# A change to a kernel

A Trainium2 kernel in raw Bass. Each change is traced through the code before it is run; then its result is given, and at the end why.

## The inputs

From the reference program:

~~~python
D_MODEL = 1024
BATCH = 1
SEQ = 512
DEPTH = 2
ROPE_THETA = 10000.0
QBLOCK = 128
NORM_EPS = 1e-6
NEG_INF = -1e30
MLA_HEADS = 8
MLA_Q_LORA = 384
MLA_KV_LORA = 256
MLA_NOPE = 64
MLA_ROPE = 32
MLA_V = 64
SWA_HEADS = 8
SWA_KV_HEADS = 2
SWA_HD = 64
SWA_WINDOW = 128
DIFF_HEADS = 4
DIFF_HD = 64
FOX_HEADS = 8
FOX_HD = 64
FORGET_BIAS_MEAN = 3.0
EVEN_WIDTH = MLA_HEADS * MLA_V + SWA_HEADS * SWA_HD
ODD_WIDTH = DIFF_HEADS * 2 * DIFF_HD + FOX_HEADS * FOX_HD
EVEN_SPLITS = [MLA_Q_LORA, MLA_KV_LORA, MLA_ROPE, SWA_HEADS * SWA_HD,
               SWA_KV_HEADS * SWA_HD, SWA_KV_HEADS * SWA_HD, EVEN_WIDTH]
ODD_SPLITS = [DIFF_HEADS * 2 * DIFF_HD, DIFF_HEADS * 2 * DIFF_HD, DIFF_HEADS * 2 * DIFF_HD,
              FOX_HEADS * FOX_HD, FOX_HEADS * FOX_HD, FOX_HEADS * FOX_HD, FOX_HEADS, ODD_WIDTH]
EVEN_IN = sum(EVEN_SPLITS)
ODD_IN = sum(ODD_SPLITS)
DEPTH_2 = 1
HEAD_DIM = D_MODEL // 16
NSA_HEADS = 6
NSA_KV_GROUPS = 2
CMP_BLOCK = 32
CMP_STRIDE = 16
def setup_inputs(seed=0):
    out = dict(first_inputs(seed))
    for name, value in second_inputs(seed + 1).items():
        if name != "x":
            out[name + "_2"] = value
    return out
def setup_inputs(seed=0):
    import zlib
    import numpy as np
    out = dict(_drawn_inputs(seed))
    spreads = {}
    factors = {'b_ada': 2.783,
     'g_pre': 4.689,
     'g_post': 5.957,
     'ev_q_norm': 8.0,
     'ev_kv_norm': 8.0,
     'ev_sinks': 8.0,
     'od_subln': 8.0,
     'cmp_pos_2': 8.0,
     'w_ck1_2': 4.346,
     'w_ck2_2': 4.326,
     'hg_norm_w_2': 5.814,
     'rel_bias_2': 4.435}
    for name, (base, spread) in spreads.items():
        noise = np.random.default_rng([zlib.crc32(name.encode()), seed]).standard_normal(out[name].shape)
        drawn = base * np.exp(spread * noise) if base else spread * noise
        out[name] = jnp.asarray(drawn.astype(out[name].dtype))
    for name, factor in factors.items():
        out[name] = (out[name] * factor).astype(out[name].dtype)
    return out
~~~

## The kernel

This version passes the check below. Parts that the changes do not touch are left out, as marked.

~~~python
from contextlib import ExitStack
import math
import numpy as np
import concourse.bass as bass
from concourse import mybir
F32 = mybir.dt.float32
ALU = mybir.AluOpType
ACT = mybir.ActivationFunctionType
AX = mybir.AxisListType
P = 128
D = 1024
S = 512
T = S // P
KT = D // P
NEG = -1e30
QL, KVL, RD = 384, 256, 32
NH = 8
MN = 64
MQ = MN + RD
DH = 4
# ... lines 21 to 70 left out
def finish_tile(L, i):
    return [("mT", L, i, 0), ("mT", L, i, 1), ("y", L, i, 0), ("y", L, i, 1)]
def next_input(L, i):
    return [("hT", L, i, 0), ("hT", L, i, 1)]
def strip_sum(chunk_):
    return ("adag", chunk_[0], chunk_[1] - 4) if chunk_[1] >= 4 else ("adac", *chunk_)
STRIP_CHUNKS = [(0, 4), (1, 0), (0, 5), (1, 1), (1, 2), (1, 4), (1, 3), (1, 5)]
GATES = [("gate0", 1, 0), ("gate0", 0, 1), ("gate0", 1, 1), ("gate0", 0, 2), ("gate0", 1, 2), ("gate0", 0, 3),
         ("gate0", 1, 3)]
FILLERS = [
    [(("w", "gate0", 0), []), (("w", "gate0", 1), [])]
    + [(("ada", *STRIP_CHUNKS[0]), [("adas", *STRIP_CHUNKS[0])])]
    + [part for now, then, gate in zip(STRIP_CHUNKS, STRIP_CHUNKS[1:], GATES) for part in
       ((("w",) + gate[:-1], [gate]), (("ada", *then), [("adas", *then)]), (("w",) + gate[:-1], [strip_sum(now)]))]
    + [
       (("wo", 0, 0), []),
       (("wo", 0, 1), finish_tile(0, 0)[:3] + [strip_sum((1, 5))] + finish_tile(0, 0)[3:] + finish_tile(0, 1)
        + next_input(1, 0) + finish_tile(0, 2) + next_input(1, 1))],
    [(("w", "gate1", 0), [("gate1", 0, i) for i in range(2, T)]),
     (("w", "ff"), [("ff",)]),
     (("w", "fq"), [("fq", m) for m in range(4)]),
     (("w", "fk"), [("fk", m) for m in range(4)]),
     (("w", "fv"), [("fv", i) for i in range(T)]),
     (("w", "gate1", 1), [("gate1", 1, i) for i in range(T)]),
     (("wo", 1, 0), []),
     (("wo", 1, 1), finish_tile(1, 0) + finish_tile(1, 1) + next_input(2, 0) + finish_tile(1, 2))],
    [(("w", "nz"), [("nz", i) for i in range(1, T)]),
     (("w", "sbqk"), [("sbq", 0), ("sbq", 1), ("sbk", 0), ("sbk", 1)]),
     (("w", "sbvz"), [("sbvz", i) for i in range(T)]),
     (("w", "hf"), [("hf", m) for m in range(3)]),
     (("w", "hz"), [("hz", i) for i in range(T)]),
     (("w", "hq"), [("hq", m) for m in range(3)]),
     (("w", "hi"), [("hi", i) for i in range(T)])],
# ... lines 104 to 112 stand in the diff
    for n, steps in SPREAD[L]:
        mine, names = names[:n], names[n:]
        ends, total = [], 0
        for t in mine:
            total += UNITS.get(t[0], KT)
            ends.append((total, t))
        at = 0
        for k in range(1, steps + 1):
            upto = total * k // steps
            counts.append(upto - at)
            done.append([t for e, t in ends if at < e <= upto])
            at = upto
    assert not names
    return counts, done
def pr_plan():
    jobs, chunks = [], []
    def chunk(name, names):
        if name not in chunks:
            chunks.append(name)
        jobs.extend(names)
        chunk_end[name] = len(jobs)
    chunk_end = {}
    def transposes(name):
        jobs.extend((name, i) for i in range(T))
    def last_tile(L):
        jobs.extend(finish_tile(L, T - 1))
        chunk_end[("wo", L, 0)] = chunk_end[("wo", L, 1)] = len(jobs)
        for i in LEFT[L]:
# ... lines 141 to 145 left out
    for c in range(4):
        if c == 3:
            jobs.extend(("hT", 0, k) for k in range(HT_FIRST))
        chunk(("ada", 0, c), [("adas", 0, c)])
        jobs.append(("adac", 0, c))
    jobs.extend(("hT", 0, k) for k in range(HT_FIRST, KT))
# ... lines 152 to 194 left out
    for c in range(T + 1):
        if c < T - 1:
            jobs.append(("kbT", c))
        if c:
            jobs.extend([("mT", 2, c - 1, 0), ("mT", 2, c - 1, 1), ("y", 2, c - 1, 0), ("y", 2, c - 1, 1)])
# ... lines 200 to 203 left out
def attention_plan(L):
# ... lines 205 to 208 left out
    elif L == 1:
        groups += [("dif", i, [[("dif", 2 * h, i), ("dif", 2 * h + 1, i)] for h in range(DH)]) for i in range(T)]
        groups += [("fox", i, [[("fox", h, i)] for h in range(NH)]) for i in range(T)]
    else:
        for i in range(T):
            groups += [(kind, i, [[(kind, h, i)] for h in range(NSH)]) for kind in ("cmp", "sel", "win")]
# ... lines 215 to 235 left out
NP = 4
HG_EARLY = (78, 84)
# ... lines 238 to 240 left out
def two_block_kernel(nc, A, C, out):
# ... lines 242 to 246 left out
    for name in jobs:
        few = name in beside or name[0] in ("kbT", "st") or name[:2] in (("mT", 2), ("y", 2))
# ... lines 249 to 253 left out
    with ExitStack() as ctx:
# ... lines 255 to 266 left out
        OB = [bank(f"OB{i}") for i in range(2)]
# ... lines 268 to 270 left out
        hT = sb("hT", [P, KT, S])
# ... lines 272 to 306 left out
        lam = sb("lam", [P, 8])
        subln = sb("subln", [P, 2 * MN])
        rsum = sb("rsum", [P, 16, NH])
# ... lines 310 to 312 left out
        fr = sb("fr", [P, 16])
# ... lines 314 to 331 left out
        a1 = carve([("dqT", (DH, S), P), ("dkT", (DH, S), P), ("dV", (T, 512), P),
                    ("fqT", (NH, S), MN + 2), ("fkT", (NH, S), MN + 2), ("fV", (T, 512), P)])
        a2 = carve([("nqT", (3, S), P), ("ksT", (S,), P), ("kwT", (S,), P), ("vs", (T, P), P),
# ... lines 335 to 338 left out
                    ("cmpok", (T, NC), P), ("hk", (NG * NC,), P), ("hv", (NG * NC,), P),
# ... lines 340 to 375 left out
        pb = stage[:, 1024:3072].rearrange("p (b n) -> p b n", b=NP)
# ... lines 377 to 425 left out
        p_done = sem("p_done")
        post = sem("post")
# ... lines 428 to 445 left out
        plan = [attention_plan(L) for L in range(3)]
        s_no, v_no, g_no, last_v = {}, {}, {}, {}
        s_units, v_units = [], []
        for L in range(3):
            for g, (kind, i, vus) in enumerate(plan[L]):
                for j, sus in enumerate(vus):
                    v_no[L, g, j] = len(v_units)
                    for su in sus:
                        s_no[su] = len(s_units)
                        s_units.append((L, g, su, len(v_units)))
                    v_units.append((L, g, j, sus))
                g_no[L, g] = len(g_no)
                last_v[L, g] = len(v_units) - 1
        post_no = {}
        for v, e in enumerate(v_units):
            if e[3][0][0] in ("dif", "cmp"):
                post_no[v] = len(post_no)
        def steps(L):
            mine = [v for v, e in enumerate(v_units) if e[0] == L]
            s_all = [s for s, e in enumerate(s_units) if e[0] == L]
            nxt = s_all[0]
            for v in mine:
                need = s_no[v_units[v][3][-1]]
# ... lines 469 to 471 left out
                yield v, v_units[v], new
        def score_operands(su):
            kind, h, i = su
            q = slice(i * P, i * P + P)
            nk = (i + 1) * P
            tail = slice(S - nk, S)
            if kind == "mla":
                return a0["mqT"][:, h, q], a0["mkT"][:, h, 0:nk], causal[:, tail], MQ ** -0.5, nk
            if kind == "swa":
                r, j = 64 * (h // 4), h % 4
                k0 = max(i - 1, 0) * P
                return (a0["sqT"][r:r + 64, j, q], a0["skT"][r:r + 64, k0:nk],
                        window[:, 256 - (nk - k0):256], MN ** -0.5, nk - k0)
            if kind == "dif":
                r = 64 * (h % 2)
                return (a1["dqT"][r:r + 64, h // 2, q], a1["dkT"][r:r + 64, h // 2, 0:nk],
                        causal[:, tail], MN ** -0.5, nk)
            if kind == "fox":
                return a1["fqT"][:, h, q], a1["fkT"][:, h, 0:nk], causal[:, tail], 1.0, nk
            r, m = 64 * (h // HPG), h % HPG
            if kind == "cmp":
                return a2["nqT"][r:r + 64, m, q], a2["kcT"][r:r + 64, 0:blocks_seen(i)], a2["B"][:, h, S - nk + CB - 1::CS], 1.0, blocks_seen(i)
            if kind in ("sel", "win"):
                k = a2["ksT" if kind == "sel" else "kwT"]
                return a2["nqT"][r:r + 64, m, q], k[r:r + 64, 0:nk], a2["B"][:, h, tail], 1.0, nk
            r = 64 * (h % 2)
            return a2["sbq"][r:r + 64, h // 2, q], a2["sbk"][r:r + 64, h // 2, 0:nk], causal[:, tail], 1.0, nk
        def value_blocks(su):
# ... lines 500 to 505 left out
            if kind == "dif":
# ... lines 507 to 509 left out
            if kind == "cmp":
# ... lines 511 to 538 left out
        def chunk_parts(name):
# ... lines 540 to 556 left out
            at = {"cq": (ev, 0, 384), "ckv": (ev, 384, 288), "sq": (ev, 672, 512), "skv": (ev, 1184, 256),
                  "kvc": (w2, 384, 512), "kw": (w2, 896, 274), "nz": (w2, 1170, 384),
                  "sbqk": (w2, 1554, 512), "sbvz": (w2, 2066, 512), "hq": (w2, 2578, 384),
                  "hf": (w2, 2962, 384), "hi": (w2, 3346, 384), "hz": (w2, 3730, 384)}
# ... lines 561 to 569 left out
        schedule = [filler_schedule(L) for L in range(3)]
# ... lines 571 to 586 left out
        def _(sp):
            for n, c in enumerate(chunks):
# ... lines 589 to 610 left out
                if c == ("w", "kw"):
                    sp.wait_ge(rep_out, 16)
                    sp.wait_ge(ob_free, g_no[1, len(plan[1]) - 1] + 1)
# ... lines 614 to 620 left out
        def _(pe):
# ... lines 622 to 636 left out
            def token_major(name, W, i, c0, n, src=hT, K=KT):
# ... lines 638 to 640 left out
            def feature_major(name, W, c0, m=P):
                b = begin(name)
                contract(b[0:m, :], lambda k: W[:, k, c0:c0 + m], lambda k: hT[:, k, :], KT).then_inc(pr_done, 1)
# ... lines 644 to 648 left out
            FEATURE = {"fq": P, "fk": P, "ff": NH, "sbq": P, "sbk": P, "hf": P, "hq": P}
# ... lines 650 to 655 left out
            def mixed_ready(L, i):
                for g in range(2):
                    freed(pe, ("mT", L, i, g))
            def input_ready(L, i):
                for g in range(2):
                    freed(pe, ("hT", L, i, g))
            def tile_matmuls(name):
                kind = name[0]
                if kind in ("mT", "hT"):
                    L, i, g = name[1:]
                    if kind == "mT" and g == 0:
                        pe.wait_ge(ob_free, g_no[L, 2 * i + 1 if L == 0 else T + i] + 1)
                    if kind == "hT":
                        ready_input(L, i)
                    rows_ = x if name[:2] == ("hT", 2) else tok
# ... lines 671 to 678 left out
                if kind == "adac":
                    freed(pe, ("adas", *name[1:]))
                    sums = strip_sums[STRIP_CHUNKS.index(name[1:]) % 2]
# ... lines 682 to 686 left out
                if kind == "adag":
                    freed(pe, ("adas", name[1], name[2] + 4))
                    sums = strip_sums[STRIP_CHUNKS.index((name[1], name[2] + 4)) % 2]
# ... lines 690 to 704 left out
                for k in range(KT):
                    w = W[:, k, :]
                    if kind in FEATURE:
                        m = name[1] if len(name) > 1 else 0
                        c0 = (m + 2 * (kind == "sbk")) * P
                        dst, l, r = b[0:FEATURE[kind], :], w[:, c0:c0 + FEATURE[kind]], hT[:, k, :]
                    else:
                        n, i = WIDTH.get(kind, 512), name[2] if kind == "y" else name[-1]
                        dst, l, r = b[:, 0:n], hT[:, k, i * P:i * P + P], w[:, 0:n]
# ... lines 714 to 720 left out
            def make_hT(upto=KT, first=0):
                for k in range(first, upto):
                    if k == 0:
                        pe.wait_ge(xn_s, T)
                    transposes(("hT", 0, k), [tok[:, i, k * P:k * P + P] for i in range(T)])
                if upto == KT:
                    drained(pe, ("hT", 0, KT - 1))
            def attention(L):
                def values(v):
                    L_, g, j, sus = v_units[v]
                    su = sus[-1]
                    ob = OB[g_no[L, g] % 2]
                    if j == 0 and g_no[L, g] >= 2:
                        pe.wait_ge(ob_free, g_no[L, g] - 1)
                    pe.wait_ge(pt_ev[v % 2], v // 2 + 1)
                    blocks = value_blocks(su)
                    w = 128 if su[0] == "dif" else 64
                    h = su[1] // 2 if su[0] == "dif" else su[1]
                    for n, vb in enumerate(blocks):
                        rows_ = blocks_seen(su[2]) if su[0] == "cmp" else P
# ... lines 741 to 744 left out
                counts, _ = schedule[L]
                fill = (None for _, tiles in FILLERS[L] for t in tiles for _ in tile_matmuls(t))
                def filler(n):
                    for _ in range(n):
                        next(fill)
                for r, (v, (_, g, j, sus), new) in enumerate(steps(L)):
                    for s in new:
# ... lines 752 to 758 left out
                        q, k, _, _, n = score_operands(s_units[s][2])
# ... lines 760 to 762 left out
                    su = sus[-1]
                    s = s_no[su]
                    if su[0] in ("dif", "cmp"):
                        pe.wait_ge(post, post_no[v] + 1)
                    else:
                        pe.wait_ge(p_done, s + 1)
                    if v >= 2:
                        pe.wait_ge(pt_ev[v % 2], v // 2)
                    n = score_operands(su)[4]
                    nb = -(-n // P)
                    for b in range(nb):
                        w = min(P, n - b * P)
                        tr = pe.transpose(PT[v % 2][0:w, b * P:b * P + P], pb[:, s % NP, b * P:b * P + w],
# ... lines 776 to 782 left out
            def output_tile(i):
                for g in range(2):
                    b = begin(("mT", 2, i, g))
# ... lines 786 to 793 left out
                drained(pe, ("mT", 2, i, 1))
                for h in range(2):
                    W = weights(("wo", 2, h))
                    b = begin(("y", 2, i, h))
                    for k in range(KT):
                        mm = pe.matmul(b[:, :], hT[:, k, i * P:i * P + P], W[:, k, :], start=(k == 0), stop=(k == KT - 1))
# ... lines 800 to 802 left out
            def last_tile(L):
                pe.wait_ge(ob_free, g_no[L, len(plan[L]) - 1] + 1)
                pe.wait_ge(masked, sum(e[0] <= L for e in s_units))
                for r in range(2):
                    pe.wait_ge(pt_ev[r], (sum(e[0] <= L for e in v_units) + 1 - r) // 2)
# ... lines 808 to 930 left out
            pe.wait_ge(ob_free, len(g_no))
            pe.wait_ge(masked, len(s_units))
            for r in range(2):
                pe.wait_ge(pt_ev[r], (len(v_units) + 1 - r) // 2)
            for c in range(T):
# ... lines 936 to 977 left out
                def feed(k):
                    for _ in range(OUT_SPREAD[k]):
                        next(beside_it, None)
# ... lines 981 to 1002 left out
        def _(act):
            seen = Ticks()
            def link(ins):
                n = seen.next("act_seq")
                ins.then_inc(act_seq, 1)
                act.wait_ge(act_seq, n)
            def give(ins, s, value):
                ins.then_inc(s, 1)
                act.wait_ge(s, value)
            def release(ins, name):
                p = prn[name]
                give(ins, pr_free[bank_of[p]], nth[p])
            def hear(s, key):
                act.wait_ge(s, seen.next(key))
            def say(ins, s, key):
                give(ins, s, seen.next(key))
            def copy(dst, src, scale=1.0):
                return act.activation(dst, src, ACT.Copy, scale=scale)
            def rsqrt(n=1):
                hear(rs_v, "rs_v")
                link(act.activation(rr[:, 0:n], rv[:, 0:n], ACT.Ln))
                say(act.activation(rr[:, 0:n], rr[:, 0:n], ACT.Exp, scale=-0.5), rs_e, "rs_e")
            def token_square(name, n):
                b = take(act, name)
                say(act.activation(t1[:, 0:n], b[:, 0:n], ACT.Square, accum_out=ss[:, 0:1]), sq_s, "sq_s")
                rsqrt()
# ... lines 1029 to 1038 left out
            def hT_even():
                act.wait_ge(mod_s, 1)
                for k in range(0, KT, 2):
                    b = take(act, ("hT", 0, k))
                    release(act.activation(hT[:, k, :], b[:, :], ACT.Identity, scale=acol[:, k:k + 1],
                                           bias=modc[:, k:k + 1]), ("hT", 0, k))
            def input_half(L, i):
# ... lines 1046 to 1048 left out
                b = take(act, ("hT", L, i, 0))
                if L == 2:
                    ins = copy(hT[:, 0:4, t], heads(b[:, :]))
                else:
                    for k in range(4):
                        ins = act.activation(hT[:, k, t], b[:, k * P:k * P + P], ACT.Identity, scale=acol[:, k:k + 1],
# ... lines 1055 to 1057 left out
                release(ins, ("hT", L, i, 0))
            def mixed_half(L, i):
                b = take(act, ("mT", L, i, 0))
                release(copy(hT[:, 0:4, i * P:i * P + P], heads(b[:, :])), ("mT", L, i, 0))
# ... lines 1062 to 1073 left out
            def tile_done(name):
                kind = name[0]
                if kind in ("gate0", "gate1"):
                    exp_neg(name, 512)
                elif kind in ("nz", "hz"):
                    exp_neg(name, 384)
                elif kind == "sbvz":
                    exp_neg(name, 256)
                elif kind == "ff":
                    act.wait_ge(ff_b, 1)
                    link(act.activation(d2[0:NH, :], d2[0:NH, :], ACT.Exp))
                    say(act.activation(d2[0:NH, :], d2[0:NH, :], ACT.Ln, bias=1.0), ff_a, "ff_a")
                    act.wait_ge(frow_s, 1)
                    act.wait_ge(pool_seq, 4)
                    for h in range(NH):
                        act.dma_start(a1["fqT"][MN + 1:MN + 2, h, :], frow[h:h + 1, :]).then_inc(frow_in, 16)
                        act.dma_start(a1["fkT"][MN:MN + 1, h, :], nfrow[h:h + 1, :]).then_inc(frow_in, 16)
                elif kind == "fq":
                    m = name[1]
                    b = take(act, name)
                    link(copy(a1["fqT"][0:MN, 2 * m, :], b[0:MN, :], MN ** -0.5))
                    release(copy(a1["fqT"][0:MN, 2 * m + 1, :], b[MN:P, :], MN ** -0.5), name)
                elif kind in ("sbq", "sbk"):
                    b = take(act, name)
                    release(copy(a2[kind][:, name[1], :], b[:, :], MN ** -0.5 if kind == "sbq" else 1.0), name)
                elif kind == "hq":
                    b = take(act, name)
                    release(copy(a2["hq"][:, name[1], :], b[:, :]), name)
                elif kind == "hf":
                    chains.append(forget_tile(name[1]))
                elif kind == "mT" and name[3] == 0:
                    mixed_half(*name[1:3])
                elif kind == "hT" and name[3] == 0:
                    input_half(*name[1:3])
                elif kind == "y" and name[3] == 0:
                    result_half(*name[1:3])
                elif kind == "y":
                    chains.append(residual_chain(*name[1:3]))
            chains = []
            def forget_tile(m):
                key, u = a2["key"][:, m, :], a2["b"][:, m, :]
                b = take(act, ("hf", m))
                release(copy(a2["hq"][:, m, :], b[:, :]), ("hf", m))
                yield
                for n in range(2):
                    hear(hg_b, "hg_b")
                    if n == 0:
                        link(act.activation(key, key, ACT.Exp))
                    link(act.activation(u, u, ACT.Exp))
                    say(act.activation(u, u, ACT.Ln, bias=1.0), hg_a, "hg_a")
                    yield
            def attention(L):
                pending = []
                def stick_tail():
                    if pending:
                        s = pending.pop()
# ... lines 1130 to 1136 stand in the diff
                        c = su[1]
                        row = g_no[L, sg] % 16
                        if su[0] != "sb":
                            stick_tail()
                        act.wait_ge(masked, s + 1)
                        if s >= NP:
                            act.wait_ge(pt_done, s_units[s - NP][3] + 1)
                        if su[0] == "sb":
                            t = (t1, t2)[s % 2][:, 0:n]
                            link(act.activation(t, zm[:, s % 2, 0:n], ACT.Abs))
                            link(act.activation(t, t, ACT.Exp, scale=-1.0))
                            say(act.activation(t, t, ACT.Ln, bias=1.0), sb_l, "sb_l")
                            stick_tail()
                            pending.append(s)
                            continue
                        give(act.activation(pb[:, s % NP, 0:n], zm[:, s % 2, 0:n], ACT.Exp,
                                            bias=nmax[:, row, c:c + 1], scale=-1.0,
                                            accum_out=rsum[:, row, c:c + 1]), p_done, s + 1)
                        if su[0] == "swa":
                            link(act.activation(esink[:, row, c:c + 1], sink[:, 0, c:c + 1], ACT.Exp,
# ... lines 1157 to 1179 stand in the diff
                link(act.activation(Y[c % 2], Y[c % 2], ACT.Exp))
                link(act.activation(kb[c % 2], kb[c % 2], ACT.Exp))
                link(act.activation(qb[c % 2], a2["b"][:, :, t], ACT.Exp))
                if c >= 2:
                    act.wait_ge(pr_free[bank_of[prn["st", c - 2]]], nth[prn["st", c - 2]])
                give(act.activation(dec[c % 2], a2["b"][:, :, c * P + P - 1:c * P + P], ACT.Exp), ye_s, c + 1)
            def output_tile(i):
                drained(act, ("y", 2, i, 1))
                yb = ybuf2[:, i % 2, :]
                say(act.activation(tok[:, i, :], yb, ACT.Copy, accum_out=ss[:, 0:1]), sq_s, "sq_s")
                hear(mean_s, "mean_s")
                say(act.activation(tok[:, i, :], yb, ACT.Square, bias=lam[:, 7:8], accum_out=ss[:, 0:1]), sq_s, "sq_s")
                rsqrt()
            def last_tile(L):
                i = T - 1
                mixed_half(L, i)
                for chain in chains:
                    for _ in chain:
                        pass
                result_half(L, i)
                for n in LEFT[L]:
                    input_half(L + 1, n)
                freed(act, ("y", L, i, 1))
                say(act.activation(stage[:, 0:D], tok[:, i, :], ACT.Square, accum_out=ss[:, 0:1]), sq_s, "sq_s")
                rsqrt()
                if L == 0:
                    rsqrt()
            nc.scalar.preload_act_table_set("natural_log_exp_and_others")
# ... lines 1208 to 1228 left out
            rsqrt(T)
# ... lines 1230 to 1263 left out
            tile_done(("gate0", 0, 0))
# ... lines 1265 to 1276 left out
            say(act.activation(lam[:, 2:4], lam[:, 0:2], ACT.Exp), lam_b, "lam_b")
            tile_done(("gate1", 0, 0))
            tile_done(("gate1", 0, 1))
            attention(1)
            act.wait_ge(ob_free, g_no[1, len(plan[1]) - 1] + 1)
            act.dma_start(a2["ck2"], A["w_ck2_2"][0]).then_inc(l2_in, 16)
            act.dma_start(a2["cv2"], A["w_cv2_2"][0]).then_inc(l2_in, 16)
            act.dma_start(a2["cmpok"], C["cmp_ok"].rearrange("(i p) n -> p i n", p=P)).then_inc(l2_in, 16)
# ... lines 1285 to 1316 left out
            tile_done(("nz", 0))
            attention(2)
            act.wait_ge(ob_free, g_no[2, len(plan[2]) - 1] + 1)
            act.dma_start(lng, rows(A["ln_g_2"], D)).then_inc(ln_in, 16)
            act.dma_start(lnb, rows(A["ln_b_2"], D)).then_inc(ln_in, 16)
            for c in range(T + 1):
# ... lines 1323 to 1327 left out
                if c:
                    b = take(act, ("mT", 2, c - 1, 0))
                    release(copy(hT[:, 0:4, (c - 1) * P:c * P], heads(b[:, :])), ("mT", 2, c - 1, 0))
                if 1 <= c < T - 1:
                    exponentials(c + 1)
                if c >= 2:
                    output_tile(c - 2)
                if c < T:
                    rsqrt(HGH)
            output_tile(T - 1)
        @block.gpsimd
        def _(pool):
            seen = Ticks()
            def own(ins):
                n = seen.next("pool_own")
# ... lines 1343 to 1347 left out
            pool.wait_ge(pv_done, last_v[0, len(plan[0]) - 1] + 1)
# ... lines 1349 to 1351 left out
            def tt(dst, a, b, op):
                return pool.tensor_tensor(dst, a, b, op)
# ... lines 1354 to 1390 left out
            nsa = [g for g, e in enumerate(plan[2]) if e[0] != "sb"][-1]
            pool.wait_ge(hgf, 3)
            pool.wait_ge(pv_done, last_v[2, nsa] + 1)
            pool.wait_ge(masked, s_no["sb", 0, 0])
# ... lines 1395 to 1408 left out
        def _(dve):
            seen = Ticks()
            def link(ins):
                n = seen.next("dve_seq")
                ins.then_inc(dve_seq, 1)
                dve.wait_ge(dve_seq, n)
            def give(ins, s, value):
                ins.then_inc(s, 1)
                dve.wait_ge(s, value)
            def release(ins, name):
                p = prn[name]
                give(ins, pr_free[bank_of[p]], nth[p])
            def hear(s, key):
                dve.wait_ge(s, seen.next(key))
            def say(ins, s, key):
                give(ins, s, seen.next(key))
            def tt(dst, a, b, op):
                return dve.tensor_tensor(dst, a, b, op)
# ... lines 1427 to 1430 left out
            def stt(dst, a, s, b, op0, op1):
                return dve.scalar_tensor_tensor(out=dst, in0=a, scalar=s, in1=b, op0=op0, op1=op1)
            def rsqrt(src, n, width, eps):
                say(ts(rv[:, 0:n], src, 1.0 / width, ALU.mult, eps, ALU.add), rs_v, "rs_v")
                newton(n)
# ... lines 1436 to 1445 left out
            def normalise(L):
                rsqrt(lam_ss[:, 0:T], T, D, EPS)
                for i in range(T):
                    say(ts(tok[:, i, :], x[:, i, :], rr[:, i:i + 1], ALU.mult), xn_s, "xn_s")
            def normalise_tile(i):
                rsqrt(lam_ss[:, i:i + 1], 1, D, EPS)
                say(ts(tok[:, i, :], x[:, i, :], rr[:, 0:1], ALU.mult), xn_s, "xn_s")
            def mixed_half(L, i):
                b = take(dve, ("mT", L, i, 1))
                release(dve.tensor_copy(hT[:, 4:8, i * P:i * P + P], b[:, :].rearrange("p (j t) -> p j t", j=4)),
                        ("mT", L, i, 1))
# ... lines 1457 to 1459 left out
            def input_half(L, i):
                t = slice(i * P, i * P + P)
                b = take(dve, ("hT", L, i, 1))
                if L == 2:
                    ins = dve.tensor_copy(hT[:, 4:8, t], b[:, :].rearrange("p (j t) -> p j t", j=4))
                else:
                    for k in range(4, KT):
                        ins = ts(hT[:, k, t], b[:, (k - 4) * P:(k - 3) * P], acol[:, k:k + 1], ALU.mult,
# ... lines 1468 to 1470 left out
                release(ins, ("hT", L, i, 1))
# ... lines 1472 to 1477 left out
            def residual_chain(L, i):
# ... lines 1479 to 1490 left out
                link(stt(yb, yb, rr[:, c], grows[L][:, :], ALU.mult, ALU.mult))
# ... lines 1492 to 1501 left out
            def modulation(L, c):
                b = take(dve, ("adac", L, c))
                if c == 0 and L:
                    drained(dve, ("hT", L - 1, KT - 1))
                release(tt(modc[:, 4 * c:4 * c + 4], b[:, 0:4], bcol[:, L, 4 * c:4 * c + 4], ALU.add),
                        ("adac", L, c))
                if c == 3:
                    say(stt(acol[:, :], modc[:, 8:16], 1.0, gpre[:, L, :], ALU.add, ALU.mult), mod_s, "mod_s")
            def hT_odd():
                for k in range(1, KT, 2):
                    b = take(dve, ("hT", 0, k))
                    release(ts(hT[:, k, :], b[:, :], acol[:, k:k + 1], ALU.mult, modc[:, k:k + 1], ALU.add),
                            ("hT", 0, k))
# ... lines 1515 to 1522 left out
            def norm_tile(name, i, width, dst):
                b = take(dve, name)
                hear(sq_s, "sq_s")
                rsqrt(ss[:, 0:1], 1, width, EPS)
# ... lines 1527 to 1529 left out
            chains = []
# ... lines 1531 to 1539 left out
            def finish_gates():
                for name, dst, z, t in late:
                    hear(sil_s, "sil_s")
                    release(tt(dst, z, t, ALU.mult), name)
                late.clear()
            def tile_done(name):
# ... lines 1546 to 1550 left out
                elif kind == "adas":
                    b = take(dve, name)
                    release(dve.tensor_copy(strip_sums[STRIP_CHUNKS.index(name[1:]) % 2], b[:, :]), name)
# ... lines 1554 to 1563 left out
                elif kind == "ff":
                    b = take(dve, name)
                    link(ts(d1[0:NH, :], b[0:NH, :], fbias[:, 0:1], ALU.add))
                    say(stt(d2[0:NH, :], d1[0:NH, :], -1.0, d1[0:NH, :], ALU.mult, ALU.min), ff_b, "ff_b")
                    hear(ff_a, "ff_a")
                    link(stt(d3[0:NH, :], d1[0:NH, :], 0.0, d2[0:NH, :], ALU.min, ALU.subtract))
# ... lines 1570 to 1589 left out
                elif kind == "hf":
                    chains.append(forget_tile(i))
                    next(chains[-1])
                elif kind == "mT" and i == 1:
                    mixed_half(*name[1:3])
                elif kind == "hT" and i == 1:
                    input_half(*name[1:3])
                elif kind == "y" and i == 1:
                    result_half(*name[1:3])
                    chains.append(residual_chain(*name[1:3]))
                    next(chains[-1])
            def forget_tile(m):
                f, key, u, v = a2["hq"][:, m, :], a2["key"][:, m, :], a2["b"][:, m, :], a2["hgt"][:, 0:S]
                yield
                drained(dve, ("hf", m))
                link(ts(key, f, CLAMP, ALU.min))
                say(stt(u, f, -1.0, f, ALU.mult, ALU.min), hg_b, "hg_b")
# ... lines 1607 to 1609 left out
                link(dve.reciprocal(key, key))
                link(stt(v, f, 0.0, u, ALU.min, ALU.subtract))
                link(ts(d3[:, :], v, -1.0, ALU.mult, LOG_FLOOR, ALU.add))
                say(stt(u, v, LOG_FLOOR, d3[:, :], ALU.subtract, ALU.min), hg_b, "hg_b")
                yield
                hear(hg_a, "hg_a")
                link(stt(d3[:, :], v, LOG_FLOOR, u, ALU.max, ALU.add))
# ... lines 1617 to 1621 left out
                give(ins, hgf, m + 1)
            late_group = []
            def finish_group(L, g, part=0):
                kind, i, vus = plan[L][g]
                no = g_no[L, g]
                dve.wait_ge(pv_done, last_v[L, g] + 1)
                ob, row = OB[no % 2], no % 16
                if kind in ("mla", "swa", "fox"):
                    den = rsum[:, row, :]
                    if kind == "swa":
                        link(tt(fr[:, 0:NH], den, esink[:, row, :], ALU.add))
                        den = fr[:, 0:NH]
                    link(dve.reciprocal(fr[:, 0:NH], den))
                    o = d1[:, :].rearrange("p (h d) -> p h d", h=NH)
                    link(tt(o, ob[:, :].rearrange("p (h d) -> p h d", h=NH), widen(fr[:, 0:NH], MN), ALU.mult))
                    dst = tok[:, i, 0:512] if kind == "mla" else tok[:, i, 512:1024]
                    give(tt(dst, dst, d1[:, :], ALU.mult), ob_free, no + 1)
                elif kind == "dif" and part == 0:
                    link(dve.reciprocal(fr[:, 0:DH], rsum[:, row, 0:NH:2]))
                    o = d1[:, :].rearrange("p (h d) -> p h d", h=DH)
                    q = d2[:, :].rearrange("p (h d) -> p h d", h=DH)
                    link(tt(o, ob[:, :].rearrange("p (h d) -> p h d", h=DH), widen(fr[:, 0:DH], 2 * MN), ALU.mult))
                    link(tt(d2[:, :], d1[:, :], d1[:, :], ALU.mult))
                    link(dve.tensor_reduce(fr[:, 4:8], q, AX.X, ALU.add))
                    say(ts(rv[:, 0:DH], fr[:, 4:8], 1.0 / (2 * MN), ALU.mult, EPS, ALU.add), rs_v, "rs_v")
                    late_group.append((L, g))
                elif kind == "dif":
                    newton(DH)
                    o = d1[:, :].rearrange("p (h d) -> p h d", h=DH)
                    link(tt(o, o, widen(rr[:, 0:DH], 2 * MN), ALU.mult))
                    link(tt(o, o, spread(subln[:, :], DH), ALU.mult))
                    dst = tok[:, i, 0:512]
                    give(tt(dst, dst, d1[:, :], ALU.mult), ob_free, no + 1)
                elif kind == "sb":
                    dst = tok[:, i, 384:640]
                    give(tt(dst, dst, ob[:, 0:256], ALU.mult), ob_free, no + 1)
                else:
                    br = ("cmp", "sel", "win").index(kind)
                    link(dve.reciprocal(fr[:, 0:NSH], rsum[:, row, 0:NSH]))
                    gate = a2["gates"][:, i, br:18:3]
                    link(tt(fr[:, 0:NSH], fr[:, 0:NSH], gate, ALU.mult))
                    o3 = ob[:, 0:384].rearrange("p (h d) -> p h d", h=NSH)
                    if br == 0:
                        give(tt(acc.rearrange("p (h d) -> p h d", h=NSH), o3, widen(fr[:, 0:NSH], MN), ALU.mult), ob_free, no + 1)
                    else:
                        o = d2[:, 0:384].rearrange("p (h d) -> p h d", h=NSH)
                        link(tt(o, o3, widen(fr[:, 0:NSH], MN), ALU.mult))
                        if br == 1:
                            give(tt(acc, acc, d2[:, 0:384], ALU.add), ob_free, no + 1)
                        else:
                            link(tt(acc, acc, d2[:, 0:384], ALU.add))
                            dst = tok[:, i, 0:384]
                            give(tt(dst, dst, acc, ALU.mult), ob_free, no + 1)
            def attention(L):
                pending = []
                def stick_tail():
                    if pending:
                        s = pending.pop()
                        n = score_operands(s_units[s][2])[4]
                        z, l = zm[:, s % 2, 0:n], (t1, t2)[s % 2][:, 0:n]
                        hear(sb_l, "sb_l")
                        link(stt(d1[:, 0:n], z, 0.0, l, ALU.max, ALU.add))
# ... lines 1684 to 1690 stand in the diff
                        row, c = g_no[L, sg] % 16, su[1]
                        if su[0] != "sb":
                            stick_tail()
                        dve.wait_ge(s_done, s + 1)
                        if s >= 2:
                            dve.wait_ge(p_done, s - 1)
                        z = zm[:, s % 2, 0:n]
                        if su[0] == "sb":
                            give(tt(z, SC[s % 2][:, 0:n], mask, ALU.add), masked, s + 1)
                            stick_tail()
                            pending.append(s)
                            continue
                        start = sink[:, 1, c:c + 1] if su[0] == "swa" else 3.0e38
                        give(dve.tensor_tensor_reduce(out=z, in0=SC[s % 2][:, 0:n], in1=mask, scale=-scale,
                                                      scalar=start, op0=ALU.add, op1=ALU.min,
# ... lines 1706 to 1735 stand in the diff
                yb = tok[:, i, :]
                mixed_half(L, i)
                for chain in chains:
                    for _ in chain:
                        pass
                result_half(L, i)
                for n in LEFT[L]:
                    input_half(L + 1, n)
                hear(sq_s, "sq_s")
                rsqrt(ss[:, 0:1], 1, D, EPS)
                link(stt(yb, yb, rr[:, 0:1], grows[L][:, :], ALU.mult, ALU.mult))
                say(tt(x[:, i, :], x[:, i, :], yb, ALU.add), x_s, "x_s")
                if L == 0:
                    square_sum(i)
                    normalise_tile(i)
            b = take(dve, ("cols",))
            release(dve.tensor_copy(cols[:, :], b[:, 0:77]), ("cols",))
            say(ts(cond[:, :], cT[:, :], -CLAMP, ALU.max), exp_b, "exp_b")
            hear(exp_c, "exp_c")
            link(ts(cond[:, :], cond[:, :], 1.0, ALU.add))
            link(dve.reciprocal(cond[:, :], cond[:, :]))
            say(tt(cond[:, :], cT[:, :], cond[:, :], ALU.mult), cond_s, "cond_s")
            link(dve.tensor_reduce(pick[:, :], ident[:, ::P // STRIPS], AX.X, ALU.add))
            def first_sums(c):
                b = take(dve, ("adas", 0, c))
                release(dve.tensor_copy((d1, d2)[c % 2][:, :], b[:, :]), ("adas", 0, c))
            first_sums(0)
# ... lines 1763 to 1777 left out
            for n in range(2):
                ins = dve.tensor_tensor_reduce(out=lamr[:, 2 * n, :], in0=lamr[:, 2 * n, :], in1=lamr[:, 2 * n + 1, :],
                                               scale=1.0, scalar=0.0, op0=ALU.mult, op1=ALU.add,
                                               accum_out=lam[:, n:n + 1])
# ... lines 1782 to 1832 left out
            tile_done(("gate0", 0, 0))
            finish_gates()
# ... lines 1835 to 1848 left out
            link(tt(lam[:, 4:5], lam[:, 3:4], lam[:, 2:3], ALU.subtract))
            link(ts(lam[:, 5:6], lam[:, 4:5], -LAM_INIT, ALU.add))
            tile_done(("gate1", 0, 0))
            finish_gates()
            tile_done(("gate1", 0, 1))
            finish_gates()
# ... lines 1855 to 1875 left out
            for name, dst in (("ckh", a2["hk"]), ("cvh", a2["hv"])):
# ... lines 1877 to 1884 left out
                link(dve.reciprocal(d2[:, 0:n], d2[:, 0:n]))
# ... lines 1886 to 1892 left out
            tile_done(("nz", 0))
            finish_gates()
# ... lines 1895 to 1899 left out
            def output_tile(i):
                yb = ybuf2[:, i % 2, :]
                hear(sq_s, "sq_s")
                say(ts(lam[:, 7:8], ss[:, 0:1], -1.0 / D, ALU.mult), mean_s, "mean_s")
                hear(sq_s, "sq_s")
                rsqrt(ss[:, 0:1], 1, D, LN_EPS)
                give(ts(yb, yb, lam[:, 7:8], ALU.add, rr[:, 0:1], ALU.mult), ln_s, i + 1)
            def mixed_half(i):
                b = take(dve, ("mT", 2, i, 1))
                release(dve.tensor_copy(hT[:, 4:8, i * P:i * P + P], b[:, :].rearrange("p (j t) -> p j t", j=4)),
                        ("mT", 2, i, 1))
            def residual_half(i, h):
# ... lines 1912 to 1915 left out
                release(stt(ybuf2[:, i % 2, w], x[:, i, w], ALPHA, b[:, :], ALU.mult, ALU.add), ("y", 2, i, h))
            for c in range(T):
                for m in range(HP):
# ... lines 1919 to 1925 left out
                    give(dve.tensor_copy(w[0:HB, :, HB:P], G[0:HB, :, GW:GW + HB]), gm_s, n + 1)
# ... lines 1927 to 1930 left out
                    give(tt(w[HB:P, :, HB:P], gm[HB:P, :, 0:HB], gm[HB:P, :, 2 * HB:3 * HB], ALU.add), gs_s, n + 1)
# ... lines 1932 to 1941 left out
                link(dve.tensor_reduce(fr[:, 0:HGH], d2[:, 0:384].rearrange("p (h d) -> p h d", h=HGH), AX.X, ALU.add))
                rsqrt(fr[:, 0:HGH], HGH, MN, EPS)
# ... lines 1944 to 1947 left out
                give(tt(dst, dst, d1[:, 0:384], ALU.mult), hof, c + 1)
                if c:
                    residual_half(c - 1, 1)
                if c < T - 1:
                    b = take(dve, ("st", c))
                    for m in range(3):
                        for r in range(2):
# ... lines 1955 to 1959 left out
                            else:
                                ins = stt(dst, dst, dec[c % 2][q, m:m + 1], src,
# ... lines 1962 to 1970 left out
class Ticks:
    def __init__(self):
        self.n = {}
    def next(self, key):
        self.n[key] = self.n.get(key, 0) + 1
        return self.n[key]
# ... lines 1977 to 1983 left out
def transposed_shape(su):
    kind, _, i = su
    if kind == "cmp":
# ... lines 1987 to 2009 left out
~~~

## The check

Each version is built for the chip and then run in the instruction-level simulator with its race detector on. The run must end, and the outputs must be finite and agree with the reference within bounds. A version can fail by a data race, a semaphore race, a deadlock, NaN or inf, wrong values, a read of memory that it has not written, or a refusal by the build. The simulator fills memory that was never written with NaN and refuses most reads of bytes that still belong to an earlier tile.

## Change 1, to the kernel above

~~~diff
--- before.py
+++ after.py
@@ -104,9 +104,12 @@
 ]
 HT_FIRST = 4
 STRIPS = 4
-SPREAD = [[(4, 5)] + [(3, 4)] * 6 + [(5, 9), (2, 1), (4, 10), (2, 1), (2, 9), (2, 5)], [(15, 15), (4, 12), (4, 8), (2, 1), (2, 5), (2, 1), (2, 1), (2, 5)], [(21, 68), (4, 14)]]
+SPREAD = [[(4, 5)] + [(3, 4)] * 6 + [(5, 9), (2, 1), (4, 10), (2, 1), (2, 9), (2, 5)], [(15, 14), (4, 13), (4, 8), (2, 1), (2, 5), (2, 1), (2, 1), (2, 5)], [(21, 68), (4, 14)]]
 LEFT = [(2,), (1, 2)]
 UNITS = {"adac": 1, "adas": 2, "adag": 1, "mT": 1, "hT": 1}
+URGENT = ("mT", "hT")
+def urgent(done):
+    return [name for name in done if name[0] in URGENT]
 def filler_schedule(L):
     names = [t for _, tiles in FILLERS[L] for t in tiles]
     counts, done = [], []
@@ -1130,7 +1133,22 @@
                         n = score_operands(s_units[s][2])[4]
                         hear(sb_a, "sb_a")
                         give(act.activation(pb[:, s % NP, 0:n], zm[:, s % 2, 0:n], ACT.Exp), p_done, s + 1)
+                def finish_behind(r_, v, done):
+                    if v >= 1 and v_units[v - 1][0] == L and last_v[L, v_units[v - 1][1]] == v - 1 \
+                            and v_units[v - 1][3][0][0] == "dif":
+                        rsqrt(DH)
+                    for chain in chains:
+                        next(chain, None)
+                    for name in done:
+                        if name[0] not in URGENT:
+                            tile_done(name)
+                        if name[0] == "hf":
+                            next(chains[-1])
+                    if L == 2 and r_ in HG_EARLY:
+                        exponentials(HG_EARLY.index(r_))
+                behind = None
                 for r_, (v, (_, g, j, sus), new) in enumerate(steps(L)):
+                    done = schedule[L][1][r_] if r_ < len(schedule[L][1]) else []
                     for s in new:
                         _, sg, su, _ = s_units[s]
                         n = score_operands(su)[4]
@@ -1157,23 +1175,17 @@
                                                 bias=nmax[:, row, c:c + 1]))
                     if s_units[-1][0] == L and s_no[sus[-1]] + LOOK >= len(s_units) - 1:
                         stick_tail()
+                    if behind:
+                        finish_behind(*behind)
                     act.wait_ge(pt_done, v + 1)
                     if v >= 2:
                         act.wait_ge(pv_done, v - 1)
                     r, w = transposed_shape(sus[-1])
                     give(copy(pts[0:r, v % 2, 0:w], PT[v % 2][0:r, 0:w]), pt_ev[v % 2], v // 2 + 1)
-                    if v >= 1 and v_units[v - 1][0] == L and last_v[L, v_units[v - 1][1]] == v - 1 \
-                            and v_units[v - 1][3][0][0] == "dif":
-                        rsqrt(DH)
-                    for chain in chains:
-                        next(chain, None)
-                    if r_ < len(schedule[L][1]):
-                        for name in schedule[L][1][r_]:
-                            tile_done(name)
-                            if name[0] == "hf":
-                                next(chains[-1])
-                    if L == 2 and r_ in HG_EARLY:
-                        exponentials(HG_EARLY.index(r_))
+                    for name in urgent(done):
+                        tile_done(name)
+                    behind = (r_, v, done)
+                finish_behind(*behind)
             def exponentials(c):
                 t = slice(c * P, c * P + P)
                 act.wait_ge(y_s, c + 1)
@@ -1684,7 +1696,37 @@
                         link(dve.tensor_tensor_scan(d2[:, 0:n][:, ::-1], d1[:, 0:n][:, ::-1],
                                                     d1[:, 0:n][:, ::-1], 0.0, ALU.add, ALU.bypass))
                         say(stt(z, d2[:, 0:n], -1.0, z, ALU.mult, ALU.add), sb_a, "sb_a")
+                def finish_weights(v, g, sus):
+                    s = s_no[sus[-1]]
+                    n = score_operands(sus[-1])[4]
+                    row = g_no[L, g] % 16
+                    if sus[-1][0] == "dif":
+                        c = sus[0][1]
+                        dve.wait_ge(p_done, s + 1)
+                        link(dve.reciprocal(fr[:, 8:9], rsum[:, row, c + 1:c + 2]))
+                        link(stt(fr[:, 8:9], fr[:, 8:9], rsum[:, row, c:c + 1], lam[:, 5:6], ALU.mult, ALU.mult))
+                        give(stt(pb[:, s % NP, 0:n], pb[:, s % NP, 0:n], fr[:, 8:9], pb[:, (s - 1) % NP, 0:n],
+                                 ALU.mult, ALU.add), post, post_no[v] + 1)
+                    if sus[-1][0] == "cmp":
+                        dve.wait_ge(p_done, s + 1)
+                        give(tt(pb[:, s % NP, 0:n], pb[:, s % NP, 0:n], a2["cmpok"][:, plan[L][g][1], 0:n], ALU.mult),
+                             post, post_no[v] + 1)
+                def finish_behind(v, done):
+                    if late_group:
+                        finish_group(*late_group.pop(), part=1)
+                    if v >= 1 and v_units[v - 1][0] == L and last_v[L, v_units[v - 1][1]] == v - 1:
+                        finish_group(L, v_units[v - 1][1])
+                    for chain in chains:
+                        next(chain, None)
+                    for name in done:
+                        if name[0] not in URGENT:
+                            tile_done(name)
+                behind = None
                 for r_, (v, (_, g, j, sus), new) in enumerate(steps(L)):
+                    done = schedule[L][1][r_] if r_ < len(schedule[L][1]) else []
+                    finish_gates()
+                    if r_:
+                        finish_weights(v, g, sus)
                     for s in new:
                         _, sg, su, _ = s_units[s]
                         _, _, mask, scale, n = score_operands(su)
@@ -1706,30 +1748,15 @@
                                                       accum_out=nmax[:, row, c:c + 1]), masked, s + 1)
                     if s_units[-1][0] == L and s_no[sus[-1]] + LOOK >= len(s_units) - 1:
                         stick_tail()
-                    s = s_no[sus[-1]]
-                    n = score_operands(sus[-1])[4]
-                    row = g_no[L, g] % 16
-                    if sus[-1][0] == "dif":
-                        c = sus[0][1]
-                        dve.wait_ge(p_done, s + 1)
-                        link(dve.reciprocal(fr[:, 8:9], rsum[:, row, c + 1:c + 2]))
-                        link(stt(fr[:, 8:9], fr[:, 8:9], rsum[:, row, c:c + 1], lam[:, 5:6], ALU.mult, ALU.mult))
-                        give(stt(pb[:, s % NP, 0:n], pb[:, s % NP, 0:n], fr[:, 8:9], pb[:, (s - 1) % NP, 0:n],
-                                 ALU.mult, ALU.add), post, post_no[v] + 1)
-                    if sus[-1][0] == "cmp":
-                        dve.wait_ge(p_done, s + 1)
-                        give(tt(pb[:, s % NP, 0:n], pb[:, s % NP, 0:n], a2["cmpok"][:, plan[L][g][1], 0:n], ALU.mult),
-                             post, post_no[v] + 1)
-                    finish_gates()
-                    if late_group:
-                        finish_group(*late_group.pop(), part=1)
-                    if v >= 1 and v_units[v - 1][0] == L and last_v[L, v_units[v - 1][1]] == v - 1:
-                        finish_group(L, v_units[v - 1][1])
-                    for chain in chains:
-                        next(chain, None)
-                    if r_ < len(schedule[L][1]):
-                        for name in schedule[L][1][r_]:
-                            tile_done(name)
+                    if r_ == 0:
+                        finish_weights(v, g, sus)
+                    if behind:
+                        finish_behind(*behind)
+                    for name in urgent(done):
+                        tile_done(name)
+                    behind = (v, done)
+                finish_gates()
+                finish_behind(*behind)
                 finish_group(L, len(plan[L]) - 1)
             def last_tile(L):
                 i = T - 1
~~~

### Trace

1. The hunks, in order.
- `SPREAD[1]` goes from `(15, 15), (4, 12)` to `(15, 14), (4, 13)`; `URGENT = ("mT", "hT")` and `urgent(done)` are new.
- ACT `attention`: the dif `rsqrt(DH)`, the chains, the non-urgent `tile_done` calls and the `HG_EARLY` exponentials go into `finish_behind`. It runs one step late, before `pt_done`; urgent tiles stay at the end of their own step.
- DVE `attention`, first part: `finish_weights` (fr, rsum, pb, `post`) and `finish_behind` are defined. `finish_gates()` moves to the top of each step, with `finish_weights` after it for `r_ > 0`.
- DVE, second part: the old tail is removed. After the masks comes `finish_behind(*behind)`, then urgent tiles. After the loop come `finish_gates()` and `finish_behind`.

2. Do the schedule counts still fit? Layer 1 has 4 dif groups of 4 units and 4 fox groups of 8, so 48 steps. The new entry sums 14+13+8+1+5+1+1+5 = 48. Names: 15 up to `fv`, 4 of `("gate1", 1, i)`, 4 of `finish_tile(1, 0)`, then 2+2+2+2+2. Layer 0: 5+24+9+1+10+1+9+5 = 64 steps for 64 units. Both match.

3. `finish_weights` ahead of the masks: can it wait for a score not yet masked? It waits `p_done` for s = 2v+1 in dif. That score must have been masked in step v-1, whose scores reach 2(v-1)+1+LOOK. This holds for LOOK of at least 2. LOOK and the body of `steps` are left out, so dif stays open on that number. For cmp one score of lookahead is enough. Step 0 is handled by `if r_ == 0`.

4. Fox operands: 15 tiles of 8 units are 120 units over 14 steps, ending at r=13 and consumed in `finish_behind` at r=14. The first fox score is s=32. With LOOK=2 it is issued at step 15, since step 14 reaches only 31. The shortened spread pays for the extra step.

5. dif `rs_v`/`rs_e` pairing: DVE runs part 1, then part 0, then chains, then tiles. ACT runs `rsqrt(DH)`, then chains, then tiles, on the same delayed v. `ff` finishes on PE at r=2 and uses d1 on DVE at r=3. Group 0 (last unit 3) writes d1 at r=5 and uses it again at r=6. No collision there.

6. `ob_free` for mT: layer 0 tile 2 is transposed at r=49 and needs group 5, whose last unit is 47. DVE finishes that group in step 49's `finish_behind`, after masks whose scores PE issued before its filler. The `pv_done` it needs, 48, comes from step 48. PE waits briefly and continues. Layer 1 tile 0 at r=27 needs a group whose last unit is 23, finished at r=25.

7. Projection banks: how many do the fillers rotate through? `OB` has 2; `SC[s % 2]` and `PT[v % 2]` have 2 each, at 512 fp32 columns, which is a whole 2 KiB bank. The Trainium skill gives PSUM eight banks per partition. That leaves 2 for tiles that run beside attention, which fits `few = name in beside or ...` and `last_tile` waiting for OB, the masks and PT before it proceeds. The allocation lines are left out, but alternation over two banks means tile n+2 begins only after tile n is released.

8. When is each kind released? adas, adac, y and similar release inside their own `tile_done`, so one step late. A gate releases only in `finish_gates`: `release(tt(dst, z, t, ALU.mult), name)`. A gate completed by PE in step r enters `late` in DVE's `finish_behind` of step r+1, and is released at the top of step r+2. Between these two points stands `for name in urgent(done): tile_done(name)` of step r+1.

9. Question: can PE be held at step r+1 on that gate's bank while DVE waits for an urgent tile behind it? Layer 0, first cycle: adas, gate, adas, adag are 13 units over 5 steps, cumulative 2, 5, 7, 10, 13. The gate ends at r=3; adag begins at r=4 and wants the gate's bank. Step 4 has no urgent tile, so DVE reaches step 5's `finish_gates` without needing more of PE. It resolves.

10. Layer 0 entering mT: the last gate ends at r=27, adas and adac at r=28, the two mT at r=29. adac waits for the gate, released at the top of DVE step 29. The two mT want the banks of adas and adac, both released in step 29's `finish_behind`, ahead of the urgent loop. It resolves.

11. Layer 1, start: cumulative 8, 17, 25. `ff` begins at r=1 and wants the bank of the gate that ended at r=0. That gate is released at the top of DVE step 2, and step 1 has no urgent tile. `fq` 0 begins at r=2 and wants the gate of r=1, released at the top of step 3. Both resolve.

12. Layer 1, second and third spread entries. The four gates take 32 units over 13 steps, r=14 to 26; 32·13//13 = 32, so `("gate1", 1, 3)` ends exactly at r=26. The next entry, (4, 8), has 1+1+8+8 = 18 units; its first step gives 18·1//8 = 2. So `done[27] = [("mT",1,0,0), ("mT",1,0,1)]`, and both are issued by PE in step 27.
- `("mT",1,0,0)` wants the bank of `("gate1",1,2)`, long released.
- `("mT",1,0,1)` wants the bank of `("gate1",1,3)`.

13. DVE step 27 by hand. `finish_gates()` at the top: gate 3 is not in `late` yet, because its `tile_done` is delayed. Then the masks. `finish_behind` runs `tile_done(("gate1",1,3))`, which leaves the gate for `finish_gates`; the prologue's pattern `tile_done(("gate1", 0, 1))` followed by `finish_gates()` shows the same split. Then the urgent loop calls `mixed_half(1, 0)` for `("mT",1,0,1)`, whose `take(dve, ("mT", L, i, 1))` waits for PE to finish that tile.
PE sits in the bank wait of `("mT",1,0,1)` for gate 3's `pr_free`. That increment is in `finish_gates` at the top of DVE step 28, behind the `take` on the same in-order queue. The removed code called `finish_gates()` in step 27 before any mT tile, so this cycle is new.

14. Can another engine break it? ACT step 27 runs gate 3's exponential and the first mT half, then needs step 28's masks. It does not release gate 3's bank, since that release belongs to DVE's multiply. The hidden lines of DVE's `tile_done` could alter this only by flushing `late` before `mixed_half`, and the printed `mixed_half` starts with the `take`.

15. Remaining places. Layer 0 hT at r=48 wants the bank of y, released in `finish_behind` of step 48, before the urgent loop. Layer 2 has no urgent fillers. Its 82 scheduled steps end with `hi` tiles, so the post-loop order strands no gate. `HG_EARLY` 78 and 84 move to steps 79 and 85, inside the loop. pb reuse remains guarded by `pt_done`.

16. Weighing: the layer 1 wait cycle at step 27 holds on every schedule, given two filler banks. PE waits for DVE's gate release, and DVE waits for PE's `("mT",1,0,1)`. The open LOOK question in step 3 would also end in a hang. No earlier data fault was found. The forecast is a deadlock, with the residual doubt on the unprinted bank assignment.

Verdict before the run: it deadlocks (chance of passing: 14 in 100).

### Result

The version deadlocked.

~~~text
DeadlockException: Deadlock detected!
simulate(): machine quiescent with 26 timeline(s) still parked — deadlock:
  Core 0: DVE waits for PE, PE waits for ACT, ACT waits for DVE.
  Core 0: DVE is stuck at I-9631 (TensorCopy, kernel.py:1467): pr_done (Sem100) is 173 and must be >= 174. PE I-2512 (Matmult, kernel.py:650) would add 1, but comes 3 instructions after I-2509, where PE is stuck; 90 more instructions would add to it.
  Core 0: PE is stuck at I-2509 (Matmult, kernel.py:650): pr_free0 (Sem101) is 44 and must be >= 45. ACT I-6483 (Activation, kernel.py:1023) would add 1, but comes 117 
~~~

## Trying a fix

Steps 12 to 14 found it: DVE's TensorCopy is the `mixed_half` take of `("mT",1,0,1)`, likely `pr_done` 174. PE's missing 45th `pr_free0` is `("gate1",1,3)`'s. The cut message's ACT Activation is likely only a later adder. `finish_gates()` must precede urgent takes, where nothing else moves.

~~~diff
--- before.py
+++ after.py
@@ -1753,4 +1753,6 @@
                     if behind:
                         finish_behind(*behind)
+                    if urgent(done):
+                        finish_gates()
                     for name in urgent(done):
                         tile_done(name)
~~~

At step 27 DVE now releases gate 3 before it takes `("mT",1,0,1)`, so PE can transpose. The new `sil_s` wait needs the gate's exponential, which ACT runs in its own `finish_behind` after masks DVE has already given. In other urgent steps `late` should be empty. The dif steps ran, which eases the doubt about LOOK. Layer 2 and scratch reuse in left-out lines remain untested, so a hidden second fault is the main risk. Chance of passing: 77 in 100.

The patched version passed the check.

The run confirms the cycle at the urgent takes and shows no second fault behind it. It does not confirm the guessed tile and bank behind the message's numbers; the patched version was not run on a chip. The patch cures the fault. Only in steps with urgent tiles does it stop holding the gate's release until the top of the next step; there DVE waits for `sil_s` earlier, and the gate's `tile_done` stays one step late. The printed code shows no other place to mend.

## Why change 1 failed

In the passing kernel, `finish_gates()` ran in each step after the previous step's gates had gone through `tile_done` and before that step's tiles, so no gate release stood behind the take of a tile whose producer needed it. The rule that decides the case comes from the code and the Trainium skill's page on PSUM: VectorE's queue is strict FIFO, so a release that stands behind a wait is not issued until that wait passes, and here the wait cannot pass without the release. A chip would hang likewise (not run).

The trace in hindsight. Steps 12 and 13 decided it, and they hold. Step 7 inferred two filler banks from left-out allocation lines; the message agrees but does not print the count. Step 14 rested on DVE's unprinted `tile_done` lines; the hang and the repair bear it out. Step 3's open LOOK is settled for the checked run: the patched version keeps `finish_weights` ahead of the masks and ends.

To carry over. When tile handling is delayed by one step but some tiles stay urgent, check that every bank release that this engine owes the urgent tile's producer is issued on the engine's in-order queue before its wait for that tile, at the steps where both kinds meet.
